# A change to a kernel

A Trainium2 kernel in raw Bass. Each change is traced through the code before it is run; then its result is given, and at the end why.

## The inputs

From the reference program:

~~~python
D_MODEL = 1024
BATCH = 1
SEQ = 256
DEPTH = 2
GRID_W = 64
MEM_LEN = 256
HEAD_DIM = 64
DA_HEADS = 4
DA_VDIM = 2 * HEAD_DIM
DA_QK = DA_HEADS * 2 * HEAD_DIM
DA_V = DA_HEADS * DA_VDIM
Q_BLOCK = 128
NA_HEADS = 8
NA_W = NA_HEADS * HEAD_DIM
NA_WIN_ROWS = 8
NA_WIN_COLS = 16
NA_QCOLS = 16
NA_KCOLS = 32
SC_W = 512
SC_K = 3
N_BRANCH = 3
BRANCH_W = 512
IN_SPLITS = (DA_QK, DA_QK, DA_V, NA_W, NA_W, NA_W, SC_W, SC_W, SC_W, N_BRANCH * D_MODEL)
IN_COLS = 7680
XA_HEADS = 4
XA_DIM = D_MODEL // XA_HEADS
D_FF = 2816
FFN_K = 3
ROPE_THETA = 10000.0
LN_EPS = 1e-5
D_MIX = D_MODEL
POOL_WIDTH = D_MIX // 4
POOL_WINDOWS = (2, 4, 8, 16)
POOL_GROUP = POOL_WIDTH // len(POOL_WINDOWS)
MOBA_WIDTH = D_MIX // 4
MOBA_HEADS = MOBA_WIDTH // HEAD_DIM
MOBA_BLOCK = 256
MOBA_TOPK = 3
MOBA_QCHUNK = 32
DIL_WIDTH = D_MIX // 4
DIL_HEADS = DIL_WIDTH // HEAD_DIM
DILATIONS = ((128, 1), (512, 4), (2048, 16))
CONV_WIDTH = D_MIX - POOL_WIDTH - MOBA_WIDTH - DIL_WIDTH
CONV_KERNEL = 31
def setup_inputs(seed=0):
    out = dict(first_inputs(seed))
    for name, value in second_inputs(seed + 1).items():
        if name != "x":
            out[name + "_2"] = value
    return out
def setup_inputs(seed=0):
    import zlib
    import numpy as np
    out = dict(_drawn_inputs(seed))
    spreads = {}
    factors = {'lam_q1': 6.622,
     'lam_q2': 4.96,
     'lam_k2': 7.276,
     'subln_g': 24.818,
     'rpb': 38.629,
     'ffn_conv_b': 8.0,
     'conv_b_2': 6.724,
     'conv_ln_b_2': 8.0}
    for name, (base, spread) in spreads.items():
        noise = np.random.default_rng([zlib.crc32(name.encode()), seed]).standard_normal(out[name].shape)
        drawn = base * np.exp(spread * noise) if base else spread * noise
        out[name] = __import__('jax').numpy.asarray(drawn.astype(out[name].dtype))
    for name, factor in factors.items():
        out[name] = (out[name] * factor).astype(out[name].dtype)
    return out
~~~

## The kernel

This version passes the check below. Parts that the changes do not touch are left out, as marked.

~~~python
import math
from contextlib import ExitStack
import numpy as np
import concourse.bass as bass
from concourse import mybir
P = 128
S = 256
D = 1024
KT = D // P
NB = KT // 2
DEPTH = 2
FF = 2816
# ... lines 13 to 25 left out
LNS = 3
# ... lines 27 to 35 left out
for _name, _n in (("ln_g", 24), ("ln_b", 24), ("ffn_w", 66), ("ffn_b", 22), ("sc_w", 12), ("subln", 1),
# ... lines 37 to 47 left out
C0 = {}
_at = 0
for _name, _n in (("ident", 128), ("rot1", 128), ("rot2", 128), ("cos1", 256), ("sin1", 256), ("inv2", 1),
                  ("emb_g", 8), ("emb_b", 8), ("fin_g", 8), ("first_g", 8)):
    C0[_name] = (_at, _at + _n)
# ... lines 53 to 57 left out
        self.sem = sem
        self.value = {k: n + 1 for n, k in enumerate(steps)}
    def at(self, key):
        return self.value[key]
# ... lines 62 to 68 left out
def plan():
    chunks, heads, steps = [], [], {}
    def add(kind, role, l, j=0, **more):
        chunks.append(dict(kind=kind, role=role, l=l, j=j, c=len(chunks), **more))
        return len(chunks) - 1
    def at(pos, *step):
        steps.setdefault(pos, []).append(step)
# ... lines 76 to 82 left out
        def at(pos, *step):
            todo.setdefault(pos, []).append(step)
# ... lines 85 to 158 left out
    for l in range(DEPTH, 2 * DEPTH):
        for f in range(2):
# ... lines 161 to 173 left out
            if f:
                continue
# ... lines 176 to 188 left out
def kernel_program(nc, xT, memT, consts, consts2, pos, par1, par2, bias, W, out):
    chunks, products, heads, steps, LAST = plan()
    END1 = 3 * DEPTH
    ctx = ExitStack()
    with ctx:
        def sb(name, shape, dt=F32, where=ctx):
            return where.enter_context(nc.sbuf_tensor(name, shape, dt))
# ... lines 196 to 202 left out
        x = sb("x", [P, KT, S])
        _lead = sb("lead", [P, 48])
        xh = sb("xh", [P, KT, S], F32R)
        xl = sb("xl", [P, KT, S], F32R)
        _trail = sb("trail", [P, 80])
        c0 = sb("c0", [P, NC0])
        ones = sb("ones", [P, P])
        par = sb("par", [P, NP1])
# ... lines 211 to 221 left out
        cen = sb("cen", [P, 2, 512], where=lnreg)
# ... lines 223 to 229 left out
        kx = sb("kx", [P, KT, S], where=kvs)
# ... lines 231 to 254 left out
        mh = sb("mh", [P, KT, S], F32R, mrg)
        ml = sb("ml", [P, KT, S], F32R, mrg)
# ... lines 257 to 260 left out
        memh = sb("memh", [P, KT, S], F32R, xat)
        meml = sb("meml", [P, KT, S], F32R, xat)
# ... lines 263 to 268 left out
        oh = sb("oh", [P, KT, S], F32R, oxs)
        ol = sb("ol", [P, KT, S], F32R, oxs)
# ... lines 271 to 298 left out
        zh = sb("zh", [P, KT, S], F32R, ff)
        zl = sb("zl", [P, KT, S], F32R, ff)
        ff.close()
        accM = ctx.enter_context(nc.psum_tensor("accM", [P, 4, 512], F32))
        scoreP = ctx.enter_context(nc.psum_tensor("scoreP", [P, 2, 512], F32))
        turnP = ctx.enter_context(nc.psum_tensor("turnP", [P, 512], F32))
        outP = ctx.enter_context(nc.psum_tensor("outP", [P, 512], F32))
        def con(name):
            return c0[:, C0[name][0]:C0[name][1]]
        ident = con("ident")
        def col(name, i, n=1, table=P1):
            a = table[name][0] + i
            return par[:, a:a + n]
# ... lines 312 to 344 left out
                    mix_bank[what["n"]] = ("out", outP[:, :])
        def sig(name, keys):
            return Signal(sem(name), keys)
        stage = {}
        for c in chunks:
            for name, what, *more in steps.get(c["c"], []):
                key = what["n"] if isinstance(what, dict) and "n" in what else what["c"] if isinstance(what, dict) \
                    else what
                stage.setdefault(name, []).append(key)
        hs = {h["n"]: h for h in heads}
        cs = [c["c"] for c in chunks]
        landed = [sem(f"landed{i}") for i in range(RAW_RING)]
        split_hi = sig("split_hi", cs)
        split_lo = sig("split_lo", cs)
        def await_split(engine, c):
            engine.wait_ge(split_lo.sem, split_lo.at(c))
        used = sig("used", [c["c"] for c in products if "ends" not in c])
        ACT_TAKES = ("dq", "dk", "va", "qb", "kb", "vb", "gb", "gc", "gate", "xk", "xv", "xq", "fu", "fg")
        DVE_TAKES = ("hc", "branch", "sg", "su")
        act_took = sig("act_took", [c["c"] for c in products if c["role"] in ACT_TAKES])
        dve_took = sig("dve_took", [c["c"] for c in products if c["role"] in DVE_TAKES])
        def finished(c):
            return (obank, (c["ends"], NB - 1)) if "ends" in c else (used, c["c"])
        def await_chunk(engine, c):
            signal, key = finished(c)
            engine.wait_ge(signal.sem, signal.at(key))
        def await_x(engine, n, b):
            if n in ended:
                engine.wait_ge(resid.sem, resid.at((n, b)))
            elif n == 0:
                engine.wait_ge(x_in[b], 16)
            else:
                engine.wait_ge(xnew.sem, xnew.at((END1, b)))
        def gain(n, k):
# ... lines 379 to 384 stand in the diff
            return (act_took if c["role"] in ACT_TAKES else dve_took), c["c"]
        norms = list(range(LAST + 1))
        covered = [c["ends"] for c in chunks if "ends" in c and c is not chunks[-1]
                   and chunks[c["c"] + 1]["role"] == "xk"]
        ended = [n for n in norms if n not in (0, END1 + 1)]
        lns = [n for n in norms if n <= END1]
        fed = [n for n in norms if n not in (END1, LAST)]
        obank = sig("obank", [(n, b) for n in ended for b in range(NB)])
        resid = sig("resid", [(n, b) for n in ended for b in range(NB)])
        squared = sig("squared", [(n, b) for n in norms for b in range(NB)])
        summed = sig("summed", [(n, b) for n in norms for b in range(1, NB - 1)])
        xsummed = sig("xsummed", [(n, b) for n in covered for b in (1, 2)])
        ystats = sig("ystats", [n for n in norms if n <= END1])
        ysums = sig("ysums", [n for n in norms if n <= END1])
        vsums = sig("vsums", norms)
        stats = sig("stats", norms)
        varied = sig("varied", norms)
        rooted = sig("rooted", norms)
        diaged = sig("diaged", norms)
        spread = sig("spread", norms)
        shifted = sig("shifted", [(n, b) for n in lns for b in range(NB)])
        centred_half = sig("centred_half", lns)
        centred = sig("centred", [(n, b) for n in lns + [LAST] for b in range(NB)])
        xnew = sig("xnew", [(n, b) for n in lns + [LAST] for b in range(NB)])
        spread_kept = sig("spread_kept", [n for n in norms if END1 < n < LAST])
        xhi = sig("xhi", [(n, b) for n in fed for b in range(NB)])
        xlo0 = sig("xlo0", [(n, 0) for n in fed if n <= END1])
        xlo1 = sig("xlo1", [(n, b) for n in fed if n <= END1 for b in range(1, NB)])
        xlo2 = sig("xlo2", [(n, b) for n in fed if n > END1 for b in range(NB)])
        x_in = [sem(f"x_in{b}") for b in range(NB)]
        c0_in = sem("c0_in")
        cc_in = sem("cc_in")
        par_in = sem("par_in")
        pos_in = sem("pos_in")
# ... lines 419 to 516 left out
        def tri(t):
            return slice(0, P) if t == 0 else slice(P, TRI)
        def keys(t):
            return slice(0, P) if t == 0 else slice(0, S)
# ... lines 521 to 528 left out
        def unpack(t, c):
# ... lines 530 to 534 left out
            return v.rearrange("p (k n) -> p k n", k=KT)
# ... lines 536 to 539 left out
        def tap(i, m):
            return hpad[:, m, i:i + S], col("conv_w", m * TAPS + i, 1, P2)
# ... lines 542 to 550 left out
        mrow, vrow = rstdb[:, :], cen[:, 1, 0:S]
        block = ctx.enter_context(nc.Block())
        @block.sync
        def _(sp):
            for b in range(NB):
                sp.dma_start(x[:, 2 * b:2 * b + 2, :], xT[:, 2 * b:2 * b + 2, :]).then_inc(x_in[b], 16)
            sp.dma_start(c0[:, :], consts).then_inc(c0_in, 16)
            nbias = 0
            for c in chunks:
                r = raw_slot(c)
                if c["c"] >= RAW_RING:
                    old = chunks[c["c"] - RAW_RING]
                    if old["kind"] == "M":
                        await_split(sp, old["c"])
                    else:
                        await_chunk(sp, old)
                src = memT if c["kind"] == "M" else W[c["p"]]
                sp.dma_start(raw[:, r, :], src).then_inc(landed[r], 16)
                for n in wins:
                    if c["c"] == by_role["dq", hs[n]["l"]][0]["c"] + 12 + hs[n]["j"]:
                        if nbias >= 3:
                            sp.wait_ge(biased.sem, biased.at(wins[nbias - 3]))
                        sp.dma_start(biasr[:, nbias % 3, :, :], bias[nbias]).then_inc(bias_in[nbias % 3], 16)
                        nbias += 1
            for b in range(NB):
                sp.wait_ge(xnew.sem, xnew.at((LAST, b)))
                sp.dma_start(out[:, 2 * b:2 * b + 2, :], x[:, 2 * b:2 * b + 2, :]).then_inc(out_done, 16)
            sp.wait_ge(out_done, 16 * NB)
        @block.gpsimd
        def _(pool):
            chain = sem("pool_chain")
            links = [0]
            def link(ins):
                links[0] += 1
                ins.then_inc(chain, 1)
                pool.wait_ge(chain, links[0])
            nc.gpsimd.memset(ones[:, :], 1.0).then_inc(set_up, 1)
            nc.gpsimd.memset(mhalf, -0.5).then_inc(set_up, 1)
            pool.wait_ge(set_up, 2)
            pool.dma_start(par[:, 0:NP1], par1[0]).then_inc(par_in, 16)
# ... lines 591 to 604 stand in the diff
                    await_chunk(pool, last)
                    pool.dma_start(cc[:, :], consts2).then_inc(cc_in, 16)
                    pool.dma_start(posi[:, :], pos).then_inc(pos_in, 16)
                if n == END1:
                    pool.wait_ge(xnew.sem, xnew.at((n, NB - 1)))
                    pool.dma_start(par[:, 0:NP2], par2[0]).then_inc(par_in, 16)
                if n == END1 + 3:
                    pool.wait_ge(xlo2.sem, xlo2.at((n, NB - 1)))
                    pool.dma_start(par[:, 0:NP2], par2[1]).then_inc(par_in, 16)
            norm(0)
            for c in chunks:
                for name, what, *more in steps.get(c["c"], []):
                    if name == "mix" and what["kind"] == "diff":
                        pool.wait_ge(omean.sem, omean.at(what["n"]))
                        nc.gpsimd.tensor_tensor(ort, oms, mhalf, ALU.pow).then_inc(oroot.sem, 1)
                    if name == "short":
                        pool.wait_ge(short_summed.sem, short_summed.at(what))
                        pool.wait_ge(act_took.sem, act_took.at(by_role["gb", what[0]][what[1]]["c"]))
                        nc.gpsimd.tensor_tensor(cv[:, :, :], cv[:, :, :], gbv[:, :, :], ALU.mult)\
                            .then_inc(yc_sum.sem, 1)
                if c["role"] == "cg":
                    pool.wait_ge(c_var.sem, c_var.at(c["l"]))
                    nc.gpsimd.tensor_tensor(croot, cvar, mhalf, ALU.pow).then_inc(c_root.sem, 1)
                if "ends" in c:
                    norm(c["ends"])
                    if c["ends"] == END1:
                        norm(END1 + 1)
        @block.scalar
        def _(act):
            BEFORE_SPLIT = ("scores", "rot", "back", "mix", "yc", "lam")
            def split(c):
                n = c["c"]
                act.wait_ge(landed[raw_slot(c)], 16 * (n // RAW_RING + 1))
                if c["kind"] == "M":
                    act.wait_ge(used.sem, used.at(c["after"]))
                    nc.scalar.activation(memh[:, :, :].rearrange("p k s -> p (k s)"), raw[:, raw_slot(c), :],
                                         ACT.Copy).then_inc(split_hi.sem, 1)
# ... lines 642 to 644 left out
                nc.scalar.activation(whi[:, hi_slot(c), :], raw[:, raw_slot(c), :], ACT.Copy).then_inc(split_hi.sem, 1)
# ... lines 646 to 653 left out
            def upper(n, b):
                for k in (2 * b, 2 * b + 1):
                    ins = nc.scalar.activation(xh[:, k, :], x[:, k, :], ACT.Copy, scale=gain(n, k))
                ins.then_inc(xhi.sem, 1)
            def square(n, b):
                if b >= 2:
                    act.wait_ge(summed.sem, summed.at((n, 1)))
                nc.scalar.activation(sq[:, b % 2, :], x[:, 2 * b:2 * b + 2, :].rearrange("p k s -> p (k s)"),
                                     ACT.Square).then_inc(squared.sem, 1)
            def norm(n, between=None, late=None):
                if END1 + 1 < n < LAST:
                    act.wait_ge(par_in, 16 * (DEPTH + 1 + (n > END1 + 3)))
                    for b in range(NB):
                        await_x(act, n, b)
                        upper(n, b)
                        if b >= 1:
                            square(n, b - 1)
                    square(n, NB - 1)
                else:
                    for b in range(NB):
                        await_x(act, n, b)
                        square(n, b)
                if between and (n > END1 or n in covered):
                    between()
                if END1 < n < LAST:
                    return
                if n == LAST:
                    for b in range(NB):
                        act.wait_ge(squared.sem, squared.at((n, b)))
                        for k in (2 * b, 2 * b + 1):
                            g0 = C0["fin_g"][0] + k
                            ins = nc.scalar.activation(x[:, k, :], x[:, k, :], ACT.Copy, scale=c0[:, g0:g0 + 1])
                        ins.then_inc(centred.sem, 1)
                    return
                if n == 0:
                    act.wait_ge(c0_in, 16)
                else:
                    act.wait_ge(par_in, 16 * (1 + (n > LNS)))
# ... lines 692 to 717 stand in the diff
                act.wait_ge(used.sem, used.at(c["c"]))
                nc.scalar.activation(dst, bank_ap, ACT.Copy).then_inc(act_took.sem, 1)
            def take(c, pos):
                r, j, l = c["role"], c["j"], c["l"]
                if "ends" in c:
                    if c["role"] == "sd" and c["f"] == 0:
                        norm(c["ends"])
                        return True
                    if c["ends"] == END1:
                        norm(END1, None, lambda: split_at(pos + 2))
                        norm(END1 + 1)
                        return True
                    norm(c["ends"], lambda: split_at(pos + 2),
                         (lambda: split_at(pos + 3)) if c["ends"] in covered else None)
                    return True
                src = banks_of[c["c"]] if c["kind"] not in ("O", "M") else None
                pair = src.rearrange("p (m s) -> p m s", m=2) if c["kind"] in ("F", "T") else None
                if r in ("dq", "dk"):
                    if j == 1:
                        act.wait_ge(roped.sem, roped.at(by_role[r, l][0]["c"]))
                    copy_out(rraw[:, (r == "dk") * 1, :], c, src)
                elif r in ("va", "vb"):
                    copy_out((va if r == "va" else vb)[:, :, j * S:(j + 1) * S], c, pair)
                elif r in ("qb", "kb"):
                    copy_out((qb if r == "qb" else kb)[:, 2 * j:2 * j + 2, :], c, pair)
                elif r in ("gb", "gc"):
                    if j == 1 and r == "gb":
                        act.wait_ge(yc_sum.sem, yc_sum.at((l, 0)))
                    if j == 1 and r == "gc":
                        act.wait_ge(dve_took.sem, dve_took.at(by_role["hc", l][0]["c"]))
                    copy_out((gbv if r == "gb" else gcv)[:, :, :], c, pair)
                elif r == "gate":
                    if c["half"] == 1:
                        old = [b for b in by_role["branch", l] if b["half"] == 0 and b["b"] == c["b"]][0]
                        act.wait_ge(dve_took.sem, dve_took.at(old["c"]))
                    act.wait_ge(used.sem, used.at(c["c"]))
                    nc.scalar.activation(gates[:, c["b"], 2 * j:2 * j + 2, :], pair, ACT.Tanh, scale=0.5)\
                        .then_inc(act_took.sem, 1)
                elif r == "branch" and c["b"] == 2:
                    key = (layer_of(c), c["half"])
                    act.wait_ge(merged.sem, merged.at(key))
                    nc.scalar.activation(mh[:, 4 * c["half"]:4 * c["half"] + 4, :], macc[:, :, :], ACT.Copy,
                                         scale=0.5).then_inc(merged_hi.sem, 1)
# ... lines 761 to 766 left out
                elif r == "fu":
                    copy_out(fu[:, j % 2, :], c, src)
                elif r == "fg":
# ... lines 770 to 772 left out
                    nc.scalar.activation(fth[:, :], fa[:, :], ACT.Tanh, scale=0.5).then_inc(f_tanh.sem, 1)
                    hidden(c)
                    return True
                elif r == "sg":
# ... lines 777 to 779 left out
                    nc.scalar.activation(fth[:, :], fa[:, :], ACT.Tanh, scale=0.5).then_inc(f_tanh.sem, 1)
# ... lines 781 to 789 left out
            def hidden(c):
# ... lines 791 to 796 left out
                nc.scalar.activation(fh[:, j % 2, :, :].rearrange("p m s -> p (m s)"), fp[:, :], ACT.Copy,
                                     scale=0.5).then_inc(f_hi.sem, 1)
            def step(name, what, part=0):
                if name == "yc":
                    j = what[1]
                    act.wait_ge(yc_sum.sem, yc_sum.at(what))
                    nc.scalar.activation(yh[:, 2, 2 * j:2 * j + 2, :], cv[:, :, :], ACT.Copy)\
# ... lines 804 to 807 left out
                elif name == "scores":
                    n, kind = what["n"], what["kind"]
                    scale = 0.125 if kind == "diff" else 1.0 if kind != "xa" else 0.0625
# ... lines 811 to 813 left out
                    for i in range(4 if kind == "diff" else 2):
                        if kind == "diff":
                            src = scoreP[:, i // 2, (i % 2) * S:(i % 2 + 1) * S]
                        elif kind == "xa":
                            src = scoreP[:, what["j"] % 2, i * S:(i + 1) * S]
                        else:
                            src = logit[:, what["j"] % 2, i, :]
                        ins = nc.scalar.activation(ew[:, e0 + i, :], src, ACT.Exp, bias=negmax[:, e0 + i:e0 + i + 1],
                                                   scale=scale, accum_out=rsum[:, s0 + i:s0 + i + 1])
                    ins.then_inc(expd.sem, 1)
                elif name == "turn":
                    n = what["n"]
                    act.wait_ge(turned.sem, turned.at(n))
                    nc.scalar.activation(eT[:, what["j"] % 2, :, :].rearrange("p a b -> p (a b)"), turnP[:, :],
                                         ACT.Copy).then_inc(turn_kept.sem, 1)
# ... lines 829 to 836 left out
                elif name == "back":
                    n, kind, j = what["n"], what["kind"], what["j"]
                    act.wait_ge(backed.sem, backed.at(n))
                    if kind == "xa":
                        dst, kw = oh[:, 2 * j:2 * j + 2, :].rearrange("p a b -> p (a b)"), {}
                        src = outP[:, :]
                    else:
                        src = outP[:, 0:S]
                        dst = head_place(kind, j, 0)
                        kw = dict(scale=gsub) if kind == "diff" else {}
                    nc.scalar.activation(dst, src, ACT.Copy, **kw).then_inc(back_hi.sem, 1)
# ... lines 848 to 850 left out
            def move_tokens(c):
# ... lines 852 to 855 left out
                for t in range(2):
                    dst = up[:, t, :] if r == "up" else v2[:, t, (r == "vd") * S:(r == "vd") * S + S]
                    ins = nc.scalar.activation(dst, pair[:, t, :], ACT.Copy, scale=root[:, t:t + 1])
                ins.then_inc(mix_moved.sem, 1)
            def gate_tanh(l):
                act.wait_ge(mix_took.sem, mix_took.at((l, "cg")))
                nc.scalar.activation(sgm[:, :], sgm[:, :], ACT.Tanh, scale=0.5).then_inc(cg_tanh.sem, 1)
# ... lines 863 to 865 left out
            def conv_norm(l):
                act.wait_ge(c_cen.sem, c_cen.at(l))
                for m in range(2):
                    ins = nc.scalar.activation(yc2[:, m, :], yc[:, m, :], ACT.Identity,
                                               bias=col("cln_b", m, 1, P2), scale=col("cln_g", m, 1, P2))
                ins.then_inc(c_norm.sem, 1)
                act.wait_ge(c_norm.sem, c_norm.at(l))
                nc.scalar.activation(sgm[:, :], yc2[:, :, :].rearrange("p a b -> p (a b)"), ACT.Tanh,
                                     scale=0.5).then_inc(c_tanh.sem, 1)
            def conv_hi(l):
                act.wait_ge(c_act.sem, c_act.at(l))
                nc.scalar.activation(zh[:, 6:8, :], yc[:, :, :], ACT.Copy, scale=0.5).then_inc(c_hi.sem, 1)
            def keep_pool(l):
                act.wait_ge(pool_done.sem, pool_done.at(l))
                nc.scalar.activation(pooled[:, :, :].rearrange("p a b -> p (a b)"), outP[:, :], ACT.Copy)\
                    .then_inc(pool_kept.sem, 1)
            def pool_hi(l):
                act.wait_ge(poolw_done.sem, poolw_done.at(l))
                for m in range(2):
                    ins = nc.scalar.activation(zh[:, m, :], outP[:, m * S:(m + 1) * S], ACT.Copy,
                                               scale=col("pool_s", m, 1, P2))
                ins.then_inc(poolw_hi.sem, 1)
            def exponent(l, i):
# ... lines 889 to 891 left out
                for t in range(2):
                    e, s0 = 2 * (i % 2) + t, 2 * (i % 4) + t
                    ins = nc.scalar.activation(ew[:, e, keys(t)], logits(i)[:, tri(t)], ACT.Exp,
                                               bias=negmax[:, e:e + 1], accum_out=rsum[:, s0:s0 + 1])
                ins.then_inc(mix_expd.sem, 1)
            def even(l, i):
                act.wait_ge(mix_inverted.sem, mix_inverted.at((l, i)))
                for t in range(2):
                    e = ew[:, 2 * (i % 2) + t, keys(t)]
                    s0 = 10 + 2 * (i % 2) + t
                    ins = nc.scalar.activation(e, e, ACT.Copy, scale=mrs[:, s0:s0 + 1])
                ins.then_inc(mix_evened.sem, 1)
            def keep_turned(l, i):
# ... lines 905 to 907 left out
                nc.scalar.activation(turned_heads(i)[:, 0:TRI], turnP[:, 0:TRI], ACT.Copy)\
                    .then_inc(mix_turn_kept.sem, 1)
            def heads_hi(l, pair):
                act.wait_ge(mix_weighed.sem, mix_weighed.at((l, 2 * pair + 1)))
                nc.scalar.activation(zh[:, 2 + pair, :], mixer_bank(f"heads {pair}")[:, 0:S], ACT.Copy)\
# ... lines 913 to 967 left out
            for c in chunks:
                pos = c["c"]
                if c["role"] in MIXER + ("wo",):
# ... lines 971 to 973 left out
                    continue
# ... lines 975 to 984 left out
        def _(pe):
# ... lines 986 to 992 left out
            def norm_stats(n):
                outB.claim(pe, vsums, n)
                if n <= END1:
                    turnB.claim(pe, ysums, n)
                    if n in covered:
                        pe.wait_ge(xsummed.sem, xsummed.at((n, 2)))
                        for h in range(2):
                            mm(turnP[:, 0:S], ones[:, :], cen[:, 0, h * S:(h + 1) * S], h == 0, False)
                        await_x(pe, n, NB - 1)
                        for h in range(2):
                            ins = mm(turnP[:, 0:S], ones[:, :], x[:, KT - 2 + h, :], False, h == 1)
                    else:
                        for k in range(KT):
                            if k % 2 == 0:
                                await_x(pe, n, k // 2)
                            ins = mm(turnP[:, 0:S], ones[:, :], x[:, k, :], k == 0, k == KT - 1)
                    ins.then_inc(ystats.sem, 1)
                for signal, key, src in ((summed, (n, NB - 2), accq), (squared, (n, NB - 1), sq[:, (NB - 1) % 2, :])):
                    pe.wait_ge(signal.sem, signal.at(key))
                    for h in range(2):
                        ins = mm(outP[:, 0:S], ones[:, :], src[:, h * S:(h + 1) * S], signal is summed and h == 0,
                                 signal is squared and h == 1)
                ins.then_inc(stats.sem, 1)
            def norm_spread(n):
                turnB.claim(pe, *((centred, (n, NB - 1)) if n in lns else (xnew, (n, NB - 1)) if n == LAST
# ... lines 1018 to 1022 left out
            def product(c, hooks, k0=0, k1=KT):
# ... lines 1024 to 1029 left out
                a_hi, a_lo = (mh, ml) if r == "mo" else (oh, ol) if r == "xo" else (zh, zl) if r == "wo" \
                    else (memh, meml) if r in ("xk", "xv") else (xh, xl)
# ... lines 1032 to 1035 left out
                if kind in ("F", "T"):
# ... lines 1037 to 1039 left out
                    for k in range(k0, k1):
                        for fn in hooks.get(k, []):
                            fn()
                        if c.get("norm") is not None and k % 2 == 0:
                            xlo = xlo2 if c["norm"] > END1 else xlo1 if k else xlo0
                            pe.wait_ge(xlo.sem, xlo.at((c["norm"], k // 2)))
                        for m in range(2):
                            first, last = k == 0 and m == 0, k == KT - 1
# ... lines 1048 to 1058 left out
                    if k1 == KT:
# ... lines 1060 to 1081 left out
                else:
# ... lines 1083 to 1104 left out
                    order = range(NB)
                    if r == "mo" and first:
                        held = claims[by_role["branch", c["l"]][-1]["c"]]
                        order = sorted(range(NB), key=lambda b: f"acc{b}" in held)
# ... lines 1109 to 1123 left out
                    if not last and k1 == KT:
                        ins.then_inc(used.sem, 1)
            def step(name, what):
# ... lines 1127 to 1132 left out
                elif name == "scores":
                    n, kind, j = what["n"], what["kind"], what["j"]
                    if kind == "diff":
# ... lines 1136 to 1138 left out
                        for i in range(4):
                            mp, t = i // 2, i % 2
                            rows = slice(64 * mp, 64 * mp + 64)
# ... lines 1142 to 1152 left out
                    else:
                        scoreB[j % 2].claim(pe, biased, n)
                        rows = slice(64 * (j % 2), 64 * (j % 2) + 64)
# ... lines 1156 to 1160 left out
                elif name == "turn":
                    n, kind, j = what["n"], what["kind"], what["j"]
                    turnB.claim(pe, turn_kept, n)
                    if kind == "diff":
                        pe.wait_ge(weighed.sem, weighed.at(n))
                        src = [wd[:, t, :] for t in range(2)]
                    else:
                        pe.wait_ge(expd.sem, expd.at(n))
                        src = [ew[:, 2 * (j % 2) + t, :] for t in range(2)]
                    for t in range(2):
                        for k in range(2):
                            ins = nc.tensor.transpose(turnP[:, k * S + t * P:k * S + (t + 1) * P],
                                                      src[t][:, k * P:(k + 1) * P], ident)
# ... lines 1174 to 1206 left out
            def scores(l, i):
# ... lines 1208 to 1211 left out
                rows = slice(64 * (j % 2), 64 * (j % 2) + 64)
# ... lines 1213 to 1244 left out
            def pool_weights(l):
# ... lines 1246 to 1248 left out
                for g in range(4):
                    rows = slice(64 * (g % 2), 64 * (g % 2) + 64)
# ... lines 1251 to 1349 left out
            pe.wait_ge(c0_in, 16)
            norm_spread(0)
            for c in chunks:
                pos = c["c"]
                if c["role"] in MIXER + ("wo",):
# ... lines 1355 to 1359 left out
                    continue
# ... lines 1361 to 1373 left out
                if n is None or c["role"] == "sd" and c["f"] == 0:
                    continue
# ... lines 1376 to 1388 left out
        def _(dve):
# ... lines 1390 to 1397 left out
            def split(c):
                n = c["c"]
                dve.wait_ge(split_hi.sem, split_hi.at(n))
                if c["kind"] == "M":
                    v.tensor_tensor(meml[:, :, :].rearrange("p k s -> p (k s)"), raw[:, raw_slot(c), :],
                                    memh[:, :, :].rearrange("p k s -> p (k s)").bitcast(F32), ALU.subtract)\
                        .then_inc(split_lo.sem, 1)
                    return
                v.tensor_tensor(wlo[:, raw_slot(c), :], raw[:, raw_slot(c), :], whi[:, hi_slot(c), :].bitcast(F32),
                                ALU.subtract).then_inc(split_lo.sem, 1)
# ... lines 1408 to 1417 left out
            def lo_part(n, b):
                dve.wait_ge(xhi.sem, xhi.at((n, b)))
                for k in (2 * b, 2 * b + 1):
                    ins = v.scalar_tensor_tensor(xl[:, k, :], x[:, k, :], gain(n, k), xh[:, k, :].bitcast(F32),
                                                 ALU.mult, ALU.subtract)
                ins.then_inc(xlo2.sem, 1)
            def norm_front(n):
# ... lines 1425 to 1435 left out
                def add_tokens(b):
                    if b == 1:
                        for d in range(2):
                            await_x(dve, n, d)
                        v.tensor_tensor(cen[:, 0, :], flat(0), flat(1), ALU.add).then_inc(xsummed.sem, 1)
                    else:
                        await_x(dve, n, 2)
                        dve.wait_ge(xsummed.sem, xsummed.at((n, 1)))
                        v.tensor_tensor(cen[:, 0, :], cen[:, 0, :], flat(2), ALU.add).then_inc(xsummed.sem, 1)
                for b in range(NB):
# ... lines 1446 to 1460 left out
                if split_here:
                    lo_part(n, NB - 1)
                    for b in range(NB - 1):
                        add_squares(b)
            def norm_var(n):
                if n <= END1:
# ... lines 1467 to 1472 left out
                    v.scalar_tensor_tensor(vrow, outP[:, 0:S], 1.0 / D, vrow, ALU.mult, ALU.subtract)\
                        .then_inc(vsums.sem, 1)
                    if n == 0:
                        dve.wait_ge(c0_in, 16)
# ... lines 1477 to 1480 left out
                    return
                dve.wait_ge(stats.sem, stats.at(n))
                own_tokens(outP[:, 0:S], sums[:, 2:4], 1).then_inc(vsums.sem, 1)
                dve.wait_ge(vsums.sem, vsums.at(n))
                v.tensor_scalar(var, sums[:, 2:4], 1.0 / D, RMS_EPS, ALU.mult, ALU.add).then_inc(varied.sem, 1)
            def norm_diag(n):
                dve.wait_ge(rooted.sem, rooted.at(n))
                diagonals(1.0 / D, sums, root, mroot, diaged.sem, None)
            def norm(n, between=None, late=None):
                norm_front(n)
                if END1 < n < LAST:
                    if n == END1 + 1:
                        between()
                        between = None
                    norm_var(n)
                    norm_diag(n)
                    if between:
                        between()
                    return
                if between and n in covered:
                    between()
                norm_var(n)
                norm_diag(n)
                if n == LAST:
                    if between:
                        between()
                else:
                    shift(n, 2)
                if late:
                    late()
                dve.wait_ge(spread.sem, spread.at(n))
                ra = turnP[:, 0:S].unsqueeze(1).broadcast_to([P, 2, S])
                def c3(b):
                    return cen[:, b % 2, :].rearrange("p (m s) -> p m s", m=2)
# ... lines 1515 to 1523 stand in the diff
                        v.tensor_tensor(bank_of_x(b), bank_of_x(b), ra, ALU.mult).then_inc(xnew.sem, 1)
                    return
                dve.wait_ge(shifted.sem, shifted.at((n, 0)))
                for m in range(2):
                    v.tensor_tensor(cen[:, 0, m * S:(m + 1) * S], x[:, m, :], turnP[:, 0:S], ALU.mult)\
                        .then_inc((centred if m else centred_half).sem, 1)
                for b in range(1, NB):
                    scale(b)
                    if b == 1:
# ... lines 1533 to 1544 stand in the diff
                dve.wait_ge(squared.sem, squared.at((n, b)))
                v.tensor_tensor(bank_of_x(b), bank_of_x(b), mrow.unsqueeze(1).broadcast_to([P, 2, S]), ALU.subtract)\
                    .then_inc(shifted.sem, 1)
            def own_tokens(rows, dst, q):
                own = diag[:, :, q, :]
                link(v.tensor_tensor(own, rows.rearrange("p (g s) -> p g s", s=P),
                                     ident.unsqueeze(1).broadcast_to([P, 2, P]), ALU.mult))
                return v.tensor_reduce(dst, own, AX, ALU.add)
            def tiny_stats(inv, centre, sums, msq_, var_, eps, done):
                link(own_tokens(outP[:, 0:S], sums[:, 2:4], 1))
                if centre:
                    link(v.scalar_tensor_tensor(msq_, sums[:, 0:2], inv * inv, sums[:, 0:2], ALU.mult, ALU.mult))
                    link(v.scalar_tensor_tensor(var_, sums[:, 2:4], inv, msq_, ALU.mult, ALU.subtract))
                    v.tensor_scalar(var_, var_, 0.0, eps, ALU.max, ALU.add).then_inc(done, 1)
                else:
                    v.tensor_scalar(var_, sums[:, 2:4], inv, eps, ALU.mult, ALU.add).then_inc(done, 1)
            def diagonals(inv, sums, root_, mroot_, done, mdone):
                for t in range(2):
                    ins = v.tensor_scalar(diag[:, t, 0, :], ident, root_[:, t:t + 1], None, ALU.mult)
                ins.then_inc(done, 1)
                if mdone is None:
                    return
                link(v.scalar_tensor_tensor(mroot_, sums[:, 0:2], inv, root_, ALU.mult, ALU.mult))
                for t in range(2):
                    ins = v.tensor_scalar(diag[:, t, 1, :], ident, mroot_[:, t:t + 1], None, ALU.mult)
                ins.then_inc(mdone, 1)
            def take(c, pos):
                r, j, l = c["role"], c["j"], c["l"]
                if "ends" in c:
                    if c["role"] == "sd" and c["f"] == 0:
                        norm_front(c["ends"])
                        return True
                    if c["ends"] == END1:
                        norm(END1)
                        norm(END1 + 1, lambda: split_at(pos + 2))
# ... lines 1580 to 1586 left out
                src = banks_of[c["c"]] if c["kind"] not in ("O", "M") else None
                pair = src.rearrange("p (m s) -> p m s", m=2) if c["kind"] in ("F", "T") else None
# ... lines 1589 to 1596 left out
                elif r == "branch":
# ... lines 1598 to 1604 left out
                    v.scalar_tensor_tensor(dst[:, :, :].rearrange("p a b -> p (a b)"),
                                           gates[:, b, :, :].rearrange("p a b -> p (a b)"), 1.0, src,
                                           ALU.add, ALU.mult).then_inc(dve_took.sem, 1)
                    if b:
# ... lines 1609 to 1612 left out
                        else:
                            ins.then_inc(merged.sem, 1)
                            dve.wait_ge(merged_hi.sem, merged_hi.at((l, half)))
                            v.scalar_tensor_tensor(ml[:, 4 * half:4 * half + 4, :], macc[:, :, :], 0.5,
                                                   mh[:, 4 * half:4 * half + 4, :].bitcast(F32),
                                                   ALU.mult, ALU.subtract).then_inc(merged_lo.sem, 1)
                elif r == "fg":
                    f = j % 2
                    dve.wait_ge(act_took.sem, act_took.at(c["c"]))
                    for m in range(2):
                        k = 2 * j + m
                        w = [col("ffn_w", 22 * i + k) for i in range(3)]
                        a = fa[:, m * S:(m + 1) * S]
                        link(v.tensor_scalar(a, fgp[:, f, m, 0:S], w[0], col("ffn_b", k), ALU.mult, ALU.add))
# ... lines 1627 to 1691 left out
            def taps(l, i0, i1):
                for i in range(i0, i1):
                    for m in range(2):
                        src, w = tap(i, m)
                        if i == 0:
                            ins = v.tensor_scalar(yc[:, m, :], src, w, col("conv_b", m, 1, P2), ALU.mult, ALU.add)
                        else:
                            ins = v.scalar_tensor_tensor(yc[:, m, :], src, w, yc[:, m, :], ALU.mult, ALU.add)
# ... lines 1700 to 1735 left out
            def heads_lo(l, pair):
                dve.wait_ge(mix_hi.sem, mix_hi.at((l, pair)))
                v.tensor_tensor(zl[:, 2 + pair, :], mixer_bank(f"heads {pair}")[:, 0:S],
                                zh[:, 2 + pair, :].bitcast(F32), ALU.subtract).then_inc(mix_lo.sem, 1)
            def pool_lo(l):
                dve.wait_ge(poolw_hi.sem, poolw_hi.at(l))
                for m in range(2):
                    ins = v.scalar_tensor_tensor(zl[:, m, :], outP[:, m * S:(m + 1) * S],
                                                 col("pool_s", m, 1, P2), zh[:, m, :].bitcast(F32),
                                                 ALU.mult, ALU.subtract)
# ... lines 1746 to 1753 left out
            def conv_centre(l):
                dve.wait_ge(c_spread.sem, c_spread.at(l))
                for q, op in ((0, ALU.mult), (1, ALU.subtract)):
# ... lines 1757 to 1765 left out
            def conv_lo(l):
                dve.wait_ge(c_hi.sem, c_hi.at(l))
                v.scalar_tensor_tensor(zl[:, 6:8, :], yc[:, :, :], 0.5, zh[:, 6:8, :].bitcast(F32), ALU.mult,
                                       ALU.subtract).then_inc(c_lo.sem, 1)
# ... lines 1770 to 1865 left out
            def hidden_lo(c):
                j = c["j"]
                dve.wait_ge(f_hi.sem, f_hi.at(c["c"]))
                v.scalar_tensor_tensor(fl[:, j % 2, :, :].rearrange("p m s -> p (m s)"), fp[:, :], 0.5,
                                       fh[:, j % 2, :, :].rearrange("p m s -> p (m s)").bitcast(F32),
                                       ALU.mult, ALU.subtract).then_inc(f_lo.sem, 1)
            def step(name, what, part=0):
                if name == "short":
# ... lines 1874 to 1876 left out
                    for i in range(3):
                        for m in range(2):
                            w = col("sc_w", 4 * i + 2 * j + m)
                            src = pc[:, m, i:i + S]
                            if i == 0:
                                ins = v.tensor_scalar(cv[:, m, :], src, w, None, ALU.mult)
                            else:
                                ins = v.scalar_tensor_tensor(cv[:, m, :], src, w, cv[:, m, :], ALU.mult, ALU.add)
# ... lines 1885 to 1887 left out
                elif name == "yc":
                    j = what[1]
                    dve.wait_ge(yc_hi.sem, yc_hi.at(what))
                    v.tensor_tensor(yl[:, 2, 2 * j:2 * j + 2, :], cv[:, :, :],
                                    yh[:, 2, 2 * j:2 * j + 2, :].bitcast(F32), ALU.subtract).then_inc(yc_lo.sem, 1)
                elif name == "lam":
                    dve.wait_ge(par_in, 16 * (what + 1))
# ... lines 1895 to 1900 left out
                    link(v.tensor_tensor(neglam, lame[:, 1:2], lame[:, 0:1], ALU.subtract))
                    link(v.tensor_tensor(neglam, neglam, col("lam_init", 0), ALU.subtract))
                    link(v.tensor_tensor(gsub, col("subln", 0), col("one_minus", 0), ALU.mult))
# ... lines 1904 to 1914 left out
                elif name == "scores":
# ... lines 1916 to 1929 left out
                    else:
                        src = scoreP[:, :, :].rearrange("p a (t s) -> p (a t) s", t=2) if kind == "diff" else \
                            scoreP[:, j % 2, :].rearrange("p (t s) -> p t s", t=2)
                        link(v.tensor_reduce(mrs[:, 0:m], src, AX, ALU.max, negate=True))
# ... lines 1934 to 1967 left out
                elif name == "back":
                    n, kind, j = what["n"], what["kind"], what["j"]
                    dve.wait_ge(back_hi.sem, back_hi.at(n))
                    if kind == "xa":
                        v.tensor_tensor(ol[:, 2 * j:2 * j + 2, :].rearrange("p a b -> p (a b)"), outP[:, :],
                                        oh[:, 2 * j:2 * j + 2, :].rearrange("p a b -> p (a b)").bitcast(F32),
                                        ALU.subtract).then_inc(back_lo.sem, 1)
                        return
                    hi, lo = head_place(kind, j, 0), head_place(kind, j, 1)
                    if kind == "diff":
                        v.scalar_tensor_tensor(lo, outP[:, 0:S], gsub, hi.bitcast(F32), ALU.mult, ALU.subtract)\
                            .then_inc(back_lo.sem, 1)
                    else:
                        v.tensor_tensor(lo, outP[:, 0:S], hi.bitcast(F32), ALU.subtract).then_inc(back_lo.sem, 1)
                elif name == "trig":
                    trig(part)
            def trig(part):
# ... lines 1985 to 1997 left out
                link(v.tensor_scalar(k, k, whole, None, ALU.subtract))
# ... lines 1999 to 2009 left out
            for c in chunks:
                pos = c["c"]
                if c["role"] in MIXER + ("wo",):
# ... lines 2013 to 2015 left out
                    continue
# ... lines 2017 to 2031 left out
def weight_chunks(i, products):
    w = np.empty((len(products), P, CH), np.float32)
    at = {"dq": 0, "dk": 512, "va": 1024, "qb": 1536, "kb": 2048, "vb": 2560, "gb": 3072, "gc": 3584, "hc": 4096}
    at2 = {"up": 0, "qm": 256, "km": 512, "vm": 768, "qd": 1024, "kd": 1280, "vd": 1536, "ca": 1792, "cg": 2048}
    for c in products:
        r, j, l = c["role"], c["j"], c["l"] % DEPTH
        if c["kind"] == "B":
            src = i["w_branch"][l, c["b"]][:, c["half"] * 512:c["half"] * 512 + 512]
        elif c["kind"] == "O":
            m = {"mo": "w_mix_out", "xo": "xa_o", "fo": "ffn_w_out", "wo": "w_out_2",
                 "sd": f"ffn{c.get('f', 0) + 1}_down_2"}[r]
            src = i[m][l][j * 256:j * 256 + 256]
        else:
# ... lines 2045 to 2058 left out
            src = i[m][l][:, n0:n0 + 256]
        k = src.shape[0] // P
        w[c["p"]] = src.reshape(k, P, -1).transpose(1, 0, 2).reshape(P, CH)
    return w
def layout(i):
    _, products, _, _, _ = plan()
    out = {}
    for name, key in (("xT", "x"), ("memT", "mem")):
        out[name] = np.ascontiguousarray(i[key][0].T.reshape(KT, P, S).transpose(1, 0, 2))
# ... lines 2068 to 2098 left out
    for l in range(DEPTH):
        lam = np.concatenate([i[k][l] for k in ("lam_q1", "lam_k1", "lam_q2", "lam_k2")])
        init = 0.8 - 0.6 * math.exp(-0.3 * l)
        par1.append(np.concatenate(
            [tiles(i["ln_g"][l]), tiles(i["ln_b"][l]), tiles(i["ffn_conv_w"][l]), tiles(i["ffn_conv_b"][l]),
# ... lines 2104 to 2119 left out
    bias = table[:, np.where(ok, dr * 31 + dc, 15 * 31)]
    out["bias"] = np.ascontiguousarray(bias.reshape(DEPTH * 8, 2, P, S).transpose(0, 2, 1, 3))
    out["W"] = weight_chunks(i, products)
    return out
def kernel(**inputs):
# ... lines 2125 to 2132 left out
    o = nc.dram_tensor("out", (P, KT, S), mb.dt.float32, kind="ExternalOutput").ap()
# ... lines 2134 to 2137 left out
~~~

## The check

Each version is built for the chip and then run in the instruction-level simulator with its race detector on. The run must end, and the outputs must be finite and agree with the reference within bounds. A version can fail by a data race, a semaphore race, a deadlock, NaN or inf, wrong values, a read of memory that it has not written, or a refusal by the build. The simulator fills memory that was never written with NaN and refuses most reads of bytes that still belong to an earlier tile. The race detector takes semaphore waits and drains, with what follows from them, as order. Queue order serves between TensorE's matmuls and transposes, except in the row-tile case below; on another engine it does not order a compute instruction's write after an earlier compute instruction's read, whatever the distance. It also counts as data races, when nothing orders them, two engines on one PSUM bank and 32-partition quadrant, reads included; two matmuls from different row tiles of one tiling mode into one bank and quadrant; and two Pool instructions in which different Q7 cores both read or both write the same 16 partitions, the cores being counted from each operand's start partition. A wait on an engine's compute instruction covers its earlier compute instructions. Most reads of SBUF or PSUM bytes last written under another tensor's name are refused, padding included.

## Change 1, to the kernel above

~~~diff
--- before.py
+++ after.py
@@ -379,6 +379,10 @@
             if n == END1 + 1:
                 return c0[:, C0["first_g"][0] + k:C0["first_g"][0] + k + 1]
             return col("norm_g", ((n - END1 - 1) % 3) * KT + k, 1, P2)
+        def affine(n, k):
+            if n == 0:
+                return [c0[:, C0[q][0] + k:C0[q][0] + k + 1] for q in ("emb_g", "emb_b")]
+            return [col(q, ((n - 1) % 3) * KT + k) for q in ("ln_g", "ln_b")]
         def taker(c):
             if c["role"] in MIXER:
                 return (mix_moved if c["kind"] == "T" else mix_took), (c["l"], c["role"])
@@ -591,14 +595,25 @@
             def norm(n):
                 pool.wait_ge(varied.sem, varied.at(n))
                 nc.gpsimd.tensor_tensor(root, var, mhalf, ALU.pow).then_inc(rooted.sem, 1)
-                if n in fed and n <= END1:
-                    for b in range(1, NB):
-                        pool.wait_ge(xhi.sem, xhi.at((n, b)))
-                        k = slice(2 * b, 2 * b + 2)
-                        nc.gpsimd.tensor_tensor(xl[:, k, :], x[:, k, :], xh[:, k, :].bitcast(F32), ALU.subtract)\
-                            .then_inc(xlo1.sem, 1)
+                if n <= END1:
+                    if n == 0:
+                        pool.wait_ge(c0_in, 16)
+                    else:
+                        pool.wait_ge(par_in, 16 * (1 + (n > LNS)))
+                    for b in range(NB):
+                        for m in range(2):
+                            k = 2 * b + m
+                            if k == 0:
+                                pool.wait_ge(centred_half.sem, centred_half.at(n))
+                            else:
+                                pool.wait_ge(centred.sem, centred.at((n, b)))
+                            g, bb = affine(n, k)
+                            ins = nc.gpsimd.tensor_scalar(x[:, k, :], cen[:, b % 2, m * S:(m + 1) * S], g, bb,
+                                                          ALU.mult, ALU.add)
+                        ins.then_inc(xnew.sem, 1)
                 if n == LNS:
                     pool.wait_ge(xnew.sem, xnew.at((n, NB - 1)))
+                    pool.wait_ge(xhi.sem, xhi.at((n, NB - 1)))
                     pool.dma_start(par[:, 0:NP1], par1[1]).then_inc(par_in, 16)
                 if n == END1 - 1:
                     last = by_role["xo", DEPTH - 1][-1]
@@ -692,26 +707,20 @@
                 if late:
                     late()
                 for b in range(NB):
+                    if n == END1:
+                        act.wait_ge(xnew.sem, xnew.at((n, b)))
+                        upper(n + 1, b)
+                        continue
                     for m in range(2):
                         k = 2 * b + m
-                        if n in lns and k == 0:
+                        if k == 0:
                             act.wait_ge(centred_half.sem, centred_half.at(n))
                         else:
                             act.wait_ge(centred.sem, centred.at((n, b)))
-                        src = cen[:, b % 2, m * S:(m + 1) * S]
-                        if n == 0:
-                            g, bb = (c0[:, C0[q][0] + k:C0[q][0] + k + 1] for q in ("emb_g", "emb_b"))
-                        else:
-                            g, bb = (col(q, ((n - 1) % 3) * KT + k) for q in ("ln_g", "ln_b"))
-                        ins = nc.scalar.activation(x[:, k, :], src, ACT.Identity, bias=bb, scale=g)
-                    ins.then_inc(xnew.sem, 1)
-                    if n in fed:
-                        act.wait_ge(xnew.sem, xnew.at((n, b)))
-                        nc.scalar.activation(xh[:, 2 * b:2 * b + 2, :], x[:, 2 * b:2 * b + 2, :], ACT.Copy)\
-                            .then_inc(xhi.sem, 1)
-                    elif n == END1:
-                        act.wait_ge(xnew.sem, xnew.at((n, b)))
-                        upper(n + 1, b)
+                        g, bb = affine(n, k)
+                        ins = nc.scalar.activation(xh[:, k, :], cen[:, b % 2, m * S:(m + 1) * S], ACT.Identity,
+                                                   bias=bb, scale=g)
+                    ins.then_inc(xhi.sem, 1)
                 if between and n <= END1 and n not in covered:
                     between()
             def copy_out(dst, c, bank_ap):
@@ -1515,9 +1524,17 @@
                 def scale(b):
                     if b >= 2:
                         dve.wait_ge(xnew.sem, xnew.at((n, b - 2)))
+                        if n in fed:
+                            dve.wait_ge(xhi.sem, xhi.at((n, b - 2)))
                     if n in lns:
                         dve.wait_ge(shifted.sem, shifted.at((n, b)))
                     v.tensor_tensor(c3(b), bank_of_x(b), ra, ALU.mult).then_inc(centred.sem, 1)
+                def lower(b):
+                    dve.wait_ge(xhi.sem, xhi.at((n, b)))
+                    dve.wait_ge(xnew.sem, xnew.at((n, b)))
+                    k = slice(2 * b, 2 * b + 2)
+                    v.tensor_tensor(xl[:, k, :], x[:, k, :], xh[:, k, :].bitcast(F32), ALU.subtract)\
+                        .then_inc((xlo1 if b else xlo0).sem, 1)
                 if n == LAST:
                     for b in range(NB):
                         dve.wait_ge(centred.sem, centred.at((n, b)))
@@ -1533,12 +1550,12 @@
                         shift(n, 3)
                     if n == END1:
                         lo_part(n + 1, b - 1)
-                    elif b == 1:
-                        dve.wait_ge(xhi.sem, xhi.at((n, 0)))
-                        v.tensor_tensor(xl[:, 0:2, :], x[:, 0:2, :], xh[:, 0:2, :].bitcast(F32), ALU.subtract)\
-                            .then_inc(xlo0.sem, 1)
+                    else:
+                        lower(b - 1)
                 if n == END1:
                     lo_part(n + 1, NB - 1)
+                else:
+                    lower(NB - 1)
                 if between and n <= END1 and n not in covered:
                     between()
             def shift(n, b):
~~~

### Trace

1. The hunks, in diff order.
- `affine(n, k)`: new helper returning the gain and bias columns, from `c0` at n = 0 and from `par` otherwise.
- Pool `norm`: the `xl` subtraction for banks 1 to 3 goes. Pool now computes `x[:, k, :]` from `cen` by `tensor_scalar` and increments `xnew`. It gains waits on `c0_in`/`par_in`, `centred_half` and `centred`, and on `xhi` before the reload of `par` at n = LNS.
- Scalar `norm`: no longer writes `x` for n <= END1. It writes `xh` straight from `cen` and increments `xhi`. At n = END1 it waits on `xnew` and calls `upper(n + 1, b)`.
- Vector `scale`: an extra `xhi` wait. New `lower(b)` writes `xl` and increments `xlo0` or `xlo1`.
- Vector loop: `lower(b - 1)` for every b, then `lower(NB - 1)`, except at END1.

2. Constants: DEPTH = 2, so END1 = 6 and LNS = 3. KT = 8, NB = 4. Layer norms are n = 0..6. `fed` leaves out only 6 and LAST.

3. Semaphore counts. `xnew` is keyed over `lns + [LAST]`, four each. Pool increments once per b for n = 0..6, and Vector once per b at LAST. `xhi` is keyed over `fed`: Scalar gives four for each n = 0..5, then `upper(7, b)` gives (7, 0..3), then later norms follow. `xlo0` gets one per n = 0..5 and `xlo1` three, now in Vector program order. Could the change of incrementer on `xnew` let a wait be met early? Vector increments for LAST only after `centred` of LAST, long after Pool's END1 increments and Scalar's `xnew.at((n, b))` waits on them. The order holds.

4. Run the ring of `cen` for n = 1. The two `centred_half`/`centred` multiplies write slot 0. Pool k = 0 waits on `centred_half`, and k = 1 on `centred` (1,0). Scalar makes the same two waits and writes `xh` columns 0 and 1. Vector's b = 1: `scale(1)` writes slot 1, `shift(n, 3)` runs, then `lower(0)` waits on `xhi` (1,0) and `xnew` (1,0). At b = 2, `scale(2)` overwrites slot 0 after `xnew` (1,0) and the new `dve.wait_ge(xhi.sem, xhi.at((n, b - 2)))`; both readers are finished. At b = 3 slot 1 is released by (1,1) of both. At END1 `n in fed` is false, and Scalar does not read `cen` there: `upper` reads `x`. So one wait on `xnew` suffices.

5. Does slot 1 survive `vrow = cen[:, 1, 0:S]` and `add_tokens` on slot 0 at the next norm? `lower(NB - 1)` made Vector wait for `xhi` and `xnew` at b = 3, and these cover the readers of both slots. For END1 the last Vector wait is `lo_part(7, 3)` on `xhi` (7,3), which Scalar increments after `xnew` (6,3). Closed.

6. Pool writes `x`; which earlier accesses must be over? Vector's `scale` read is covered by `centred`. Scalar's `square` read precedes `shift`, which waits on `squared`, and `shift` precedes the multiply. TensorE's `ystats` reads of `x` precede its later `spread` increment on the same engine, and Vector waits `spread.at(n)` before any multiply; a wait covers earlier instructions. `shift(n, 3)` touches bank 3 while Pool is on bank 0; the bytes are disjoint. Later accesses: `lower` waits on `xnew`, so Vector's residual update follows Pool. Scalar's next `square` waits on `resid` through `await_x`, or on `xnew` (6,b) at n = 7.

7. Scalar lost its `xnew` wait before writing `xh`. Is anyone still reading the old `xh`? Vector's `lower` of the previous norm precedes `centred`. TensorE's products on the old `xh` precede `obank`, which ends the chunk that opens norm n, and `await_x` on `resid` stands before. The old Pool reader is gone. `xl` is written by Vector, behind the same chain.

8. `par` reuse. At n = 3, Pool waits on its own `xnew` (3,3), so its reads of `par` are complete, and on `xhi` (3,3) for Scalar's reads. Vector's earlier reads stand before `centred` (3,3). At n = 6 Pool waits on `xnew` (6,3); Scalar reads no layer gain there, only `first_g` in `c0` through `gain(7, k)`. Scalar's reads for n = 5 were waited for by Vector's `lower`, ahead of `centred` (6,·). No DMA overtakes a reader. At n = 5 the `consts2` load loses the `xhi` wait before it, but it has `await_chunk(pool, last)` and `centred` (5,3) ahead; the latter follows `xhi` (5,1), hence Scalar's work before it. The memory overlaps of `cc` are in lines left out.

9. Is there a cycle? Pool norm(n): `varied`, then `centred` (n,0), `xnew` (n,0), and so on. Vector's `scale(2)` needs Pool and Scalar at b = 0, which need only Vector's first multiplies. `lower(0)` stands after `scale(1)` and needs b = 0 only. `lower(3)` follows `scale(3)`. Scalar at b needs `centred` (n,b), and `late()` runs before its loop, so Vector's `late()` finds `split_hi` given. At END1 Scalar waits for `xnew` (6,0), Pool gives it after `centred` (6,0), and `lo_part(7, 0)` in Vector's b = 1 trip then gets `xhi` (7,0). Pool's waits on `par_in`, 16 for n = 1..3 and 32 for n = 4..6, are fed by DMAs Pool itself issued earlier; `c0_in` comes from the sync queue. No loop closes.

10. Legality of the Pool instruction: `x`, `cen`, `c0` and `par` are SBUF, each operand fp32 on 128 partitions starting at 0, with two [P, 1] scalars of one dtype. The Trainium skill's PSUM page forbids GpSimd any PSUM operand; none is here. Successive Pool writes go to different columns with the same start partition, so each Q7 core keeps its own partitions. The skill does not list `tensor_scalar` for Pool by name, but nothing printed refuses it.

11. Values. Scalar rounds fma(cen, g, b) to F32R; Pool rounds a multiply and an add. The difference is at most an fp32 rounding, and `xl = x - xh` absorbs it because it subtracts the actual `xh` from the actual `x`. The products see xh + xl close to x, as before. The affine form at n = 0 uses `emb_g` and `emb_b`, otherwise ((n - 1) % 3) * 8 + k, unchanged.

12. Weighing: no step found a fault. The riskiest new access is Vector's overwrite of `cen` slot b % 2 with two engines reading it; `xhi.at((n, b - 2))` beside `xnew.at((n, b - 2))` closes it. What remains is unseen lines, such as aliases of `cen`. The forecast is a pass.

Verdict before the run: it passes the check (chance of passing: 85 in 100).

### Result

The version passed the check. It also gave the right result on a Trainium2 chip.

## Why change 1 passed

A near version failed with a data race:

~~~text
RaceCondition: Single-core race (core 0)
WRITE(par) without proper synchronization with prior op READ(par) which is Activation instruction #308, but this WRITE is only synchronized with Activation instructions through #307. The current op is SDMA packets on SWDGE queue 0 (qPoolDynamic) engines 0,1,2,3,4,5,6,7,8,9,10,11,12,13,14,15 (#1 on engine 0).
Prior Instruction I-1672 : ACT Activation wait:S[centred]>=15 out=[dt.float32r@xh_set+1024:[[2048, 128], [1, 256]]] in=[dt.float32@cen_set:[[1024, 128], [1, 256]], dt.float32@par_set+44:[[407, 128], [1, 1]], dt.float32@par_set+20:[[407, 128], [1, 1]], 0] func=ActivationFunctionType.Identity 
[cut]
~~~

From that version to this one:

~~~diff
--- before.py
+++ after.py
@@ -614,4 +614,5 @@
                 if n == LNS:
                     pool.wait_ge(xnew.sem, xnew.at((n, NB - 1)))
+                    pool.wait_ge(xhi.sem, xhi.at((n, NB - 1)))
                     pool.dma_start(par[:, 0:NP1], par1[1]).then_inc(par_in, 16)
                 if n == END1 - 1:
~~~

The riskiest spot is the reload `pool.dma_start(par[:, 0:NP1], par1[1])` at n = LNS = 3. Before the change, `xnew` was Scalar's signal for the very instructions that read `par`, so `pool.wait_ge(xnew.sem, xnew.at((n, NB - 1)))` protected those reads; Pool's subtraction loop had also waited on `xhi` for b = 1 to 3. Now Pool itself increments `xnew`, while Scalar reads the same gain and bias columns to write `xh`. The old wait covers only Pool.

The near version lacked `pool.wait_ge(xhi.sem, xhi.at((n, NB - 1)))`. Its message names I-1672, with `S[centred]>=15`, which is key (3, 2): 3·4 + 3. It reads `par_set+20` and `par_set+44`, that is 16 + k in `ln_g` and 24 + 16 + k in `ln_b`, so k = 4. Pool was ordered only through Activation #307, likely k = 3: `centred` (3,3) comes from `scale(3)`, which waits on `xhi` (3,1). Nothing ordered k = 4 onwards before the DMA.

The added wait covers Scalar's last read, k = 7. The rule, from the check's description and the message, is that a write needs a wait covering every earlier read on another engine. The near version on a chip is not run.

The trace in hindsight. The forecast was right. Step 8 decided it: it gave Pool's own `xnew` (3,3) for Pool's reads of `par` and `xhi` (3,3) for Scalar's, and the near version's message confirms that the second wait is needed. Step 12 ranked the `cen` overwrite as the riskiest access; the run shown broke at `par` instead, though step 8 had closed that. Step 8 left the memory overlaps of `cc`, step 12 the aliases of `cen`, and both rested on left-out lines; the simulator pass leaves no race reported there. Step 10's doubt whether Pool takes `tensor_scalar` with two [P, 1] scalars is settled by the build and the right result on the chip. The near version's fault is absent here.

To carry over. When a semaphore's increment moves to another engine, recheck each wait on it that guards a buffer reload: the reads of engines that still read the buffer need a wait that covers them, directly or through another engine's waits, here `xhi` beside `xnew` before the DMA into `par`.
